# Opening phase of the projection: finer first loads of x and w, and a new order of the first eight accumulation groups

A Trainium2 kernel in raw Bass, reviewed for correctness before it was run.

## The reference

~~~python
import jax, jax.numpy as jnp
from jax import lax
import numpy as np
D_MODEL = 1024
BATCH = 1
SEQ = 1024
DEPTH = 1
A_W = D_MODEL // 2
CONV_A = 31
B_W = D_MODEL // 2
CONV_B = 3
C_HEADS = 8
C_HEAD_DIM = 64
C_W = C_HEADS * C_HEAD_DIM
Q_BLOCK = 128
M_HEADS = 4
M_HEAD_DIM = 64
M_W = M_HEADS * M_HEAD_DIM
MEM_LEN = 256
N_BRANCH = 4
ALPHA = (2.0 * DEPTH) ** 0.25
BETA = (8.0 * DEPTH) ** -0.25
LN_EPS = 1e-5
SPLITS = (
    2 * A_W, A_W,
    B_W, B_W, B_W, B_W,
    C_W, C_W, C_W, C_HEADS, C_W,
    M_W, M_W,
    N_BRANCH * D_MODEL,
)
IN_COLS = sum(SPLITS)
SPLIT_CUTS = tuple(int(c) for c in np.cumsum(SPLITS)[:-1])
kernel_name = 'hybrid_gated_conformer_shortconv_fox_memxattn'
def _layer_norm(x, g, b):
    xf = x.astype(jnp.float32)
    mu = jnp.mean(xf, axis=-1, keepdims=True)
    var = jnp.mean(jnp.square(xf - mu), axis=-1, keepdims=True)
    y = ((xf - mu) * lax.rsqrt(var + LN_EPS)).astype(x.dtype)
    return y * g + b
def _causal_dwconv(x, w):
    k_width, ch = w.shape
    return lax.conv_general_dilated(
        x, w[:, None, :].astype(x.dtype), window_strides=(1,),
        padding=[(k_width - 1, 0)],
        dimension_numbers=('NWC', 'WIO', 'NWC'),
        feature_group_count=ch)
def _forgetting_attention(q, k, v, logf):
    bsz, seq, heads, dh = q.shape
    scale = dh ** -0.5
    cum = jnp.cumsum(logf, axis=1).transpose(0, 2, 1)
    outs = []
    for i in range(seq // Q_BLOCK):
        q0, end = i * Q_BLOCK, (i + 1) * Q_BLOCK
        s = jnp.einsum('bqhd,bkhd->bhqk', q[:, q0:end], k[:, :end]).astype(jnp.float32) * scale
        decay = cum[:, :, q0:end, None] - cum[:, :, None, :end]
        q_pos = q0 + jnp.arange(Q_BLOCK)
        k_pos = jnp.arange(end)
        causal = q_pos[:, None] >= k_pos[None, :]
        s = jnp.where(causal, s + decay, -jnp.inf)
        p = jax.nn.softmax(s, axis=-1).astype(v.dtype)
        outs.append(jnp.einsum('bhqk,bkhd->bqhd', p, v[:, :end]))
    return jnp.concatenate(outs, axis=1)
def _cross_attention(q, k, v):
    dh = q.shape[-1]
    s = jnp.einsum('bshd,bmhd->bhsm', q, k).astype(jnp.float32) * (dh ** -0.5)
    p = jax.nn.softmax(s, axis=-1).astype(v.dtype)
    return jnp.einsum('bhsm,bmhd->bshd', p, v)
def setup_inputs(seed: int = 0) -> dict:
    key = jax.random.key(seed)
    ks = jax.random.split(key, 20)
    f32 = jnp.float32
    nrm = lambda k, shape, scale: jax.random.normal(k, shape, f32) * scale
    return {
        'x': nrm(ks[0], (BATCH, SEQ, D_MODEL), 1.0),
        'mem': nrm(ks[1], (BATCH, MEM_LEN, D_MODEL), 1.0),
        'w_in': nrm(ks[2], (DEPTH, D_MODEL, IN_COLS), D_MODEL ** -0.5),
        'b_forget': jax.random.uniform(ks[3], (DEPTH, C_HEADS), f32, 1.0, 5.0),
        'conv_a_w': nrm(ks[4], (DEPTH, CONV_A, A_W), CONV_A ** -0.5),
        'conv_a_b': nrm(ks[5], (DEPTH, A_W), 0.02),
        'ln_a_g': 1.0 + nrm(ks[6], (DEPTH, A_W), 0.05),
        'ln_a_b': nrm(ks[7], (DEPTH, A_W), 0.02),
        'conv_b_w': nrm(ks[8], (DEPTH, CONV_B, B_W), CONV_B ** -0.5),
        'w_kv_mem': nrm(ks[9], (DEPTH, D_MODEL, 2 * M_W), D_MODEL ** -0.5),
        'mem_ln_g': 1.0 + nrm(ks[10], (D_MODEL,), 0.05),
        'mem_ln_b': nrm(ks[11], (D_MODEL,), 0.02),
        'p_a': nrm(ks[12], (DEPTH, A_W, D_MODEL), BETA * A_W ** -0.5),
        'p_b': nrm(ks[13], (DEPTH, B_W, D_MODEL), BETA * B_W ** -0.5),
        'p_c': nrm(ks[14], (DEPTH, C_W, D_MODEL), BETA * C_W ** -0.5),
        'p_m': nrm(ks[15], (DEPTH, M_W, D_MODEL), BETA * M_W ** -0.5),
        'w_out': nrm(ks[16], (DEPTH, D_MODEL, D_MODEL), BETA * D_MODEL ** -0.5),
        'ln_g': 1.0 + nrm(ks[17], (DEPTH, D_MODEL), 0.05),
        'ln_b': nrm(ks[18], (DEPTH, D_MODEL), 0.02),
    }
def reference(x, mem, w_in, b_forget, conv_a_w, conv_a_b, ln_a_g, ln_a_b, conv_b_w,
              w_kv_mem, mem_ln_g, mem_ln_b, p_a, p_b, p_c, p_m, w_out, ln_g, ln_b):
    bsz, seq, _ = x.shape
    mem_n = _layer_norm(mem, mem_ln_g, mem_ln_b)
    for l in range(DEPTH):
        proj = x @ w_in[l]
        (a_glu, a_gate, b_h, b_b, b_c, b_gate, c_q, c_k, c_v, c_f, c_gate,
         m_q, m_gate, g) = jnp.split(proj, SPLIT_CUTS, axis=-1)
        a_u, a_v = jnp.split(a_glu, 2, axis=-1)
        a = _causal_dwconv(a_u * jax.nn.sigmoid(a_v), conv_a_w[l]) + conv_a_b[l]
        a = jax.nn.silu(_layer_norm(a, ln_a_g[l], ln_a_b[l]))
        y_a = (a * jax.nn.silu(a_gate)) @ p_a[l]
        hb = b_b * _causal_dwconv(b_c * b_h, conv_b_w[l])
        y_b = (hb * jax.nn.silu(b_gate)) @ p_b[l]
        q = c_q.reshape(bsz, seq, C_HEADS, C_HEAD_DIM)
        k = c_k.reshape(bsz, seq, C_HEADS, C_HEAD_DIM)
        v = c_v.reshape(bsz, seq, C_HEADS, C_HEAD_DIM)
        logf = jax.nn.log_sigmoid((c_f + b_forget[l]).astype(jnp.float32))
        o_c = _forgetting_attention(q, k, v, logf).reshape(bsz, seq, C_W)
        y_c = (o_c * jax.nn.silu(c_gate)) @ p_c[l]
        mk, mv = jnp.split(mem_n @ w_kv_mem[l], 2, axis=-1)
        o_m = _cross_attention(
            m_q.reshape(bsz, seq, M_HEADS, M_HEAD_DIM),
            mk.reshape(bsz, MEM_LEN, M_HEADS, M_HEAD_DIM),
            mv.reshape(bsz, MEM_LEN, M_HEADS, M_HEAD_DIM)).reshape(bsz, seq, M_W)
        y_m = (o_m * jax.nn.silu(m_gate)) @ p_m[l]
        gates = jax.nn.sigmoid(g.reshape(bsz, seq, N_BRANCH, D_MODEL))
        merged = (gates[:, :, 0] * y_a + gates[:, :, 1] * y_b
                  + gates[:, :, 2] * y_c + gates[:, :, 3] * y_m)
        out = merged @ w_out[l]
        x = _layer_norm(ALPHA * x + out, ln_g[l], ln_b[l])
    return x
_drawn_inputs = setup_inputs
def setup_inputs(seed=0):
    import zlib
    import numpy as np
    out = dict(_drawn_inputs(seed))
    spreads = {}
    factors = {'mem': 5.878,
     'b_forget': 188.16,
     'conv_a_b': 64.0,
     'ln_a_g': 200.0,
     'ln_a_b': 200.0,
     'w_kv_mem': 5.636,
     'mem_ln_g': 8.0,
     'mem_ln_b': 22.44,
     'p_m': 5.514,
     'ln_b': 2.909,
     'conv_a_w': 2.865,
     'conv_b_w': 8.0,
     'p_b': 8.0,
     'p_c': 64.0}
    for name, (base, spread) in spreads.items():
        noise = np.random.default_rng([zlib.crc32(name.encode()), seed]).standard_normal(out[name].shape)
        drawn = base * np.exp(spread * noise) if base else spread * noise
        out[name] = __import__('jax').numpy.asarray(drawn.astype(out[name].dtype))
    for name, factor in factors.items():
        out[name] = (out[name] * factor).astype(out[name].dtype)
    return out
~~~

## The kernel before

This version passed the check below.

Parts that the change does not touch are left out, as marked.

~~~python
from contextlib import ExitStack
import concourse.bass as bass
from concourse import mybir
F32 = mybir.dt.float32
F32R = mybir.dt.float32r
ACT = mybir.ActivationFunctionType
ALU = mybir.AluOpType
AX = mybir.AxisListType
P = 128
BIG = 1.0e30
def hybrid_mixer(nc, xT, x, mem, w_in, b_forget, conv_a_wT, conv_a_b, ln_a_g, ln_a_b, conv_b_wT,
                 w_kv_mem, mem_ln_g, mem_ln_b, p_a, p_b, p_c, p_m, w_out, ln_g, ln_b, out):
    D, T = xT.shape
    KT = D // P
    HALF = T // 2
    NT = T // P
    DT = D // P
    CONV_A, A_W = conv_a_wT.shape[1], conv_a_wT.shape[0]
    CONV_B, B_W = conv_b_wT.shape[1], conv_b_wT.shape[0]
    PAD_A, PAD_B = CONV_A - 1, CONV_B - 1
    HEADS = b_forget.shape[0]
    DH = 64
    C_W = HEADS * DH
    MEM = mem.shape[0]
    MT = MEM // P
    M_W = w_kv_mem.shape[1] // 2
    M_HEADS = M_W // DH
    CT = A_W // P
    MP = M_W // P
    QSCALE = DH ** -0.5
    ALPHA = 2.0 ** 0.25
    EPS = 1e-5
# ... lines 33 to 41 left out
    PAIRS = ([("a_v", 0), ("a_u", 0), ("a_v", 1), ("a_u", 1)]
             + [(name, i) for i in range(2) for name in ("b_c", "b_h", "b_gate", "b_b")]
             + [("g", i) for i in range(4 * DT // 2)] + [("a_gate", 0), ("a_gate", 1)])
    NP = len(PAIRS)
    G0 = 12
    AG0 = NP - 2
    ORDER = (1, 5, 6, 2, 7, 3, 4)
    SEQ = [(u, p) for u in range(2, NP) for p in ORDER]
    NQ = len(SEQ)
    SLOT_OF = {up: j for j, up in enumerate(SEQ)}
    RING = 5
    COPY_NO, SUM_NO, TANH_NO = {}, {}, {}
# ... lines 54 to 60 left out
    S_ADDS = [(u, s) for u in range(2, NP) for s in (1, 3, 2, 4)]
    S_NO = {us: n + 1 for n, us in enumerate(S_ADDS)}
    GATE_PAIRS = [u for u in range(NP) if PAIRS[u][0] == "g"]
    S_C = 3
    S_M = S_C + 4 * CT
    S_P = S_M + 1
    BR_A, BR_B, BR_C, BR_M = 0, 1, 2, 3
    P_TILES = ([(BR_A, dt) for dt in range(DT)] + [(BR_B, dt) for dt in range(DT)] + [(BR_C, 0), (BR_C, 1)]
               + [(BR_M, dt) for dt in range(DT)] + [(BR_C, dt) for dt in range(2, DT)])
    S_END = S_P + len(P_TILES)
    TILE = {S_P + n: bd for n, bd in enumerate(P_TILES)}
    S_OF = {bd: s for s, bd in TILE.items()}
    IN_M = 2 * DT
# ... lines 74 to 80 left out
    CONV_OPS = 2 * (CONV_A - 1)
    assert at == CONV_OPS * CT
    ADD_NO, ADDM_NO = {}, {}
# ... lines 84 to 88 left out
    BASE = (nc.sbuf_base + 63) // 64 * 64
    KB = 1024
    def at_(name, shape, dt, off):
        return nc.alloc_sbuf_tensor_at(name, shape, dt, offset=BASE + off)
    KH = KT // 2
# ... lines 94 to 106 left out
    WA = PAD_A + T
# ... lines 108 to 216 left out
    cum_dram = nc.dram_tensor("cum_scratch", [HEADS, T], F32, kind="Internal").ap()
    g_dram = nc.dram_tensor("gate_scratch", [4 * DT, P, T], F32, kind="Internal").ap()
    z_dram = nc.dram_tensor("z_scratch", [2 * CT, P, T], F32, kind="Internal").ap()
    ctx = ExitStack()
    with ctx:
        pj = ctx.enter_context(nc.psum_tensor("pj", [P, 4, HALF], F32))
        pt = ctx.enter_context(nc.psum_tensor("pt", [P, 2, HALF], F32))
        po = ctx.enter_context(nc.psum_tensor("po", [P, 2, HALF], F32))
        def bank(n):
            return pj[:, n, :] if n < 4 else pt[:, n - 4, :] if n < 6 else po[:, n - 6, :]
        def bank_x(u):
            return bank(3 * (u % 2))
        def bank_y(u):
            return bank(3 * (u % 2) + 1)
        def bank_z(u):
            return bank(3 * (u % 2) + 2)
        def sem(name):
            return ctx.enter_context(nc.semaphore(name))
        s_xr = {n: sem(f"x_block_loaded_{n}") for n in ("11a", "11b", "21", "12", "22")}
        s_wp0 = {n: sem(f"w_first_pair_loaded_{n}") for n in ("11", "12", "2")}
        s_wp1 = [sem(f"w_second_pair_loaded{n}") for n in range(2)]
        s_ehi = sem("first_w_hi_made")
        s_elo = sem("first_w_lo_made")
        s_grp = sem("first_half_accumulated")
        s_tanh0 = sem("first_tanh_made")
        s_wp = [sem(f"w_pair_loaded{i}") for i in range(2)]
        s_xbh = sem("x_block_hi_made")
        s_xbl = sem("x_block_lo_made")
        s_xbt = sem("x_block_sum_made")
        s_sadd = sem("w_sum_made")
# ... lines 247 to 351 left out
        F_STEPS = 9
        STK_HEAD = 3
        STK_PAIR = 2 * STK_HEAD
        X_M = 2 * CT + 2
        UNITS = 2 * NT
# ... lines 357 to 360 left out
        TB_HEAD = sum(len(batches(i)) for i in range(NT))
        TB_PAIR = 2 + 2 * TB_HEAD
        def tb_before(u):
            return 2 + (u // NT) * TB_HEAD + sum(len(batches(i)) for i in range(u % NT))
        PV_PAIR = 2 * (NT // 2)
        assert TB_PAIR % 2 == 0
        M_FILL = [(S_M, h, k, KT) for h in range(2) for k in range(KT)]
        M_FILL += [(s, h, k, CT) for s in range(S_P, S_P + IN_M) for h in range(2) for k in range(CT)]
        PER = len(M_FILL) // (2 * NT)
        assert PER * 2 * NT == len(M_FILL)
        M_ENDS, P_ENDS, M_SPLITS = {}, {}, {0: [S_M + 1]}
# ... lines 372 to 381 left out
        def pieces(nk):
            return slice(0, nk // 4 or 1), slice(nk // 4 or 1, nk)
        def raw_count(s_half, j):
            return 16 * (s_half + j // 2 + 1)
# ... lines 386 to 396 left out
        def _(sp):
            def load_w(s, j, src, nk):
                sp.wait_ge(s_wlo, 2 * (s - 1))
                sp.sem_inc(s_passed[1], 1)
                sp.dma_start(w_raw[:, j % 2, 0:nk, :], src).then_inc(s_wld[j % 2], 16)
            def wcols(c0):
                if not isinstance(c0, int):
                    c0 = sp.snap(c0)
                return w_in[:, bass.ds(c0, P)].rearrange("(k p) c -> p k c", p=P)
            xv = xT.rearrange("(k p) t -> p k t", p=P)
            def pair_src(u, k0, k1, c0, c1):
                name, i = PAIRS[u]
                c = col[name] + 2 * P * i
                return w_in[k0 * P:k1 * P, c + c0:c + c1].rearrange("(k p) c -> p k c", p=P)
            def load_pair(u):
                if u < 4:
                    sp.wait_ge(s_elo, 4 * (u - 1))
                else:
                    sp.wait_ge(s_rlo, max(SLOT_OF[u - 2, p] for p in ORDER) + 1)
                sp.dma_start(w_pair[u % 2][:, :, :], pair_src(u, 0, KT, 0, 2 * P)).then_inc(s_wp[u % 2], 16)
            sp.dma_start(r11[:, 0:2, :], xv[:, 0:2, 0:HALF]).then_inc(s_xr["11a"], 16)
            sp.dma_start(w_pair[0][:, 0:KH, 0:P], pair_src(0, 0, KH, 0, P)).then_inc(s_wp0["11"], 16)
            sp.dma_start(r11[:, 2:4, :], xv[:, 2:4, 0:HALF]).then_inc(s_xr["11b"], 16)
            sp.dma_start(w_pair[0][:, KH:KT, 0:P], pair_src(0, KH, KT, 0, P)).then_inc(s_wp0["12"], 16)
            sp.dma_start(r21[:, :, :], xv[:, KH:KT, 0:HALF]).then_inc(s_xr["21"], 16)
            sp.dma_start(w_pair[0][:, :, P:2 * P], pair_src(0, 0, KT, P, 2 * P)).then_inc(s_wp0["2"], 16)
            sp.dma_start(r12[:, :, :], xv[:, 0:KH, HALF:T]).then_inc(s_xr["12"], 16)
            for n in range(2):
                sp.dma_start(w_pair[1][:, :, n * P:(n + 1) * P],
                             pair_src(1, 0, KT, n * P, (n + 1) * P)).then_inc(s_wp1[n], 16)
            sp.dma_start(r22[:, :, :], xv[:, KH:KT, HALF:T]).then_inc(s_xr["22"], 16)
            for t, src in ((cwa[:, :, :], conv_a_wT.rearrange("(c p) k -> p c k", p=P)),
                           (cwb[:, :, :], conv_b_wT.rearrange("(c p) k -> p c k", p=P)),
                           (cab[:, :], conv_a_b),
                           (lag[:, :], ln_a_g),
                           (lab[:, :], ln_a_b)):
                sp.dma_start(t, src).then_inc(s_conp, 16)
            def store_z(u, home, z0, count):
                for n in range(2):
# ... lines 436 to 456 left out
            sp.wait_ge(s_as, CT)
            sp.dma_start(x12_raw[:, :, :], xv[:, 0:KH, HALF:T]).then_inc(s_x12, 16)
            sp.wait_ge(s_prod, SLOT_OF[NP - 1, 5] + 1)
            sp.dma_start(wkv[:, :, :], w_kv_mem.rearrange("(k p) c -> p k c", p=P)).then_inc(s_wkv, 16)
# ... lines 461 to 555 left out
                sp.dma_start(out[(NT - 1) * P:NT * P, h * HALF:(h + 1) * HALF],
                             y_tok[:, (NT - 1) % 2, h * HALF:(h + 1) * HALF]).then_inc(s_store[(NT - 1) % 2], 16)
            for i in range(2):
                sp.wait_ge(s_store[i], 16 * (NT // 2 + i))
        def first_w(e):
            if e < RING:
                return ring_hi[:, e, :, :], ring_lo[:, e, :, :]
            return first_hi[e - RING][:, :, :], first_lo[e - RING][:, :, :]
        def first_src(e):
            k0, c0 = e % 2 * KH, e // 2 % 2 * P
            return w_pair[e // 4][:, k0:k0 + KH, c0:c0 + P]
        @block.tensor
        def _(pe):
            w_of = {1: (xT_hi, xT_lo, 0, 0), 2: (xT_hi, xT_lo, 0, KH), 3: (xT_hi, xT_lo, 1, KH)}
            def x_block(p, k):
                if p in w_of:
                    hi, lo, h, k0 = w_of[p]
                    return hi[:, h, k0 + k, :], lo[:, h, k0 + k, :]
                n = {5: 0, 6: 1, 7: 2, 4: 3}[p]
                return t_hi[n][:, k, :], t_lo[n][:, k, :]
            def product(j):
                u, p = SEQ[j]
# ... lines 578 to 604 left out
                    dst = bank_x(u)
                elif p == 3:
                    pe.wait_ge(s_copy, COPY_NO[u, 5])
                    dst = bank_z(u)
                else:
                    pe.wait_ge(s_sum, SUM_NO[u, 7])
                    dst = bank_x(u)
                pe.wait_ge(s_rlo, j + 1)
                if u == 2 and p in (5, 6, 7, 4):
                    pe.wait_ge(s_xbl, {5: 6, 6: 7, 7: 8, 4: 9}[p])
                for k in range(KH):
                    hi, lo = x_block(p, k)
                    w_h, w_l = ring_hi[:, j % RING, k, :], ring_lo[:, j % RING, k, :]
                    nc.tensor.matmul(dst, w_h, hi, start=k == 0 and p in (1, 2, 5), stop=False, skip_group_check=True)
                    nc.tensor.matmul(dst, w_h, lo, start=False, stop=False, skip_group_check=True)
                    mm = nc.tensor.matmul(dst, w_l, hi, start=False, stop=k == KH - 1,
                                          skip_group_check=True)
                mm.then_inc(s_prod, 1)
            def channel_step(ct, done):
                for h in range(2):
                    for r in (ln_hi[ct % 2], ln_lo[ct % 2]):
                        mm = nc.tensor.matmul(po[:, h, :], ones_ln[:, :], r[:, h * HALF:(h + 1) * HALF],
                                              start=ct == 0 and r is ln_hi[0], stop=ct == CT - 1 and r is ln_lo[1])
                mm.then_inc(done, 1)
            for g in range(8):
                u, n, h = g // 2 % 2, g % 2, g // 4
                for k in range(KT):
                    e = 4 * u + 2 * n + k // KH
                    if h == 0 and k % KH == 0:
                        pe.wait_ge(s_elo, e + 1)
                    if g == 0 and k in (0, 2, KH):
                        pe.wait_ge(s_xbl, k // 2 + 1)
                    if g == 4 and k % KH == 0:
                        pe.wait_ge(s_xbl, 4 + k // KH)
                    w_h, w_l = first_w(e)
                    nc.tensor.matmul(bank(g), w_h[:, k % KH, :], xT_hi[:, h, k, :], start=k == 0, stop=False)
                    nc.tensor.matmul(bank(g), w_h[:, k % KH, :], xT_lo[:, h, k, :], start=False, stop=False)
                    mm = nc.tensor.matmul(bank(g), w_l[:, k % KH, :], xT_hi[:, h, k, :], start=False, stop=k == KT - 1)
                mm.then_inc(s_grp, 1)
            for j in range(NQ):
                for ct, (u, i) in enumerate(((AG0 - 4, 3), (AG0 - 4, 4), (AG0 - 3, 0), (AG0 - 3, 1))):
                    if here(j, u, i):
                        if ct == 0:
                            pe.wait_ge(s_cst, 3)
                        pe.wait_ge(s_lml, ct + 1)
                        channel_step(ct, s_lmm)
                for ct, (u, i) in enumerate(((AG0 - 2, 1), (AG0 - 2, 2), (AG0 - 1, 0), (AG0 - 1, 1))):
                    if here(j, u, i):
# ... lines 653 to 657 left out
            def hs(h):
                return slice(h * HALF, (h + 1) * HALF)
            def k_steps(s, j, h, k0, k1, bank, nk=KT):
                for k in range(k0, k1):
                    for e, piece in enumerate(pieces(nk)):
                        if h == 0 and k == piece.start:
                            pe.wait_ge(s_wlo, 2 * s + 1 + e)
                    hi, lo = xT_hi[:, h, k, :], xT_lo[:, h, k, :]
                    nc.tensor.matmul(pj[:, bank, :], w_hi[:, j % 2, k, :], hi, start=k == 0, stop=False)
                    nc.tensor.matmul(pj[:, bank, :], w_hi[:, j % 2, k, :], lo, start=False, stop=False)
                    mm = nc.tensor.matmul(pj[:, bank, :], w_lo[:, j % 2, k, :], hi, start=False, stop=k == nk - 1)
                if k1 == nk:
                    mm.then_inc(s_pj, 1)
            def p_steps(s, h, k0, k1, b):
                br, dt = TILE[s]
                hi, lo, z0 = z_tiles(br)
                nk = p_k(s)
                for k in range(k0, k1):
                    for e, piece in enumerate(pieces(nk)):
                        if h == 0 and k == piece.start:
                            pe.wait_ge(s_wlo, 2 * s + 1 + e)
                    if h == 0 and dt == 0:
                        pe.wait_ge(s_zl, z0 + k + 1)
                    nc.tensor.matmul(bank(b), w_hi[:, s % 2, k, :], hi[k][:, hs(h)], start=k == 0, stop=False)
                    nc.tensor.matmul(bank(b), w_hi[:, s % 2, k, :], lo[k][:, hs(h)], start=False, stop=False)
                    mm = nc.tensor.matmul(bank(b), w_lo[:, s % 2, k, :], hi[k][:, hs(h)], start=False,
                                          stop=k == nk - 1)
                if k1 == nk:
# ... lines 686 to 718 left out
            for h in range(2):
                for k in range(KT):
                    for r in (xT_hi, xT_lo):
                        mm = nc.tensor.matmul(po[:, h, :], wf_stack[:, k, :], r[:, h, k, :],
                                              start=k == 0 and r is xT_hi, stop=k == KT - 1 and r is xT_lo)
                mm.then_inc(s_f, 1)
            scores_ps = pj[:, 2:4, :].rearrange("p a b -> p (a b)")
            def scores(c, u):
# ... lines 727 to 731 left out
                L = max(i + 1, 2) * P
                parts = [(0, min(L, HALF))] + ([(HALF, max(L, HALF + 2 * P))] if L > HALF else [])
                for k0, k1 in parts:
                    nc.tensor.matmul(scores_ps[:, k0:k1], q_stack[:, a, i * P:(i + 1) * P],
                                     k_stack_hi[:, a, k0:k1], start=True, stop=False)
                    mm = nc.tensor.matmul(scores_ps[:, k0:k1], q_stack[:, a, i * P:(i + 1) * P],
                                          k_stack_lo[:, a, k0:k1], start=False, stop=True)
                mm.then_inc(s_s, 1)
            def turn(c, u):
# ... lines 741 to 743 left out
                for n, slots in enumerate(batches(i)):
                    x_ = tb_before(u) + n
                    pe.wait_ge(s_tlo, TB_PAIR * c + x_ - 1)
                    for q, slot in enumerate(slots):
                        kt = top - slot
                        mm = nc.tensor.transpose(pt[:, x_ % 2, q * P:(q + 1) * P],
                                                 probs[:, u % 2, kt * P:(kt + 1) * P], ident[:, :])
                    mm.then_inc(s_tb, 1)
# ... lines 752 to 821 left out
            with pe.Fori(0, CT - 1) as c:
                pair(c, False)
            pair(CT - 1, True)
            TB, PV, UN = TB_PAIR * CT, PV_PAIR * CT, UNITS * CT
            def mscores(w):
# ... lines 827 to 831 left out
                for a in range(2):
                    q = (q_stack, q_stack1)[m][:, a, i * P:(i + 1) * P]
                    o = pj[:, 2 + w % 2, a * MEM:(a + 1) * MEM]
                    nc.tensor.matmul(o, q, km_hi[:, 2 * m + a, :], start=True, stop=False)
                    mm = nc.tensor.matmul(o, q, km_lo[:, 2 * m + a, :], start=False, stop=True)
                mm.then_inc(s_s, 1)
            def mweigh(g):
                pe.wait_ge(s_tlo, TB + 2 * g + 2)
                pe.wait_ge(s_oadd, PV + 2 * g)
                for a in range(2):
                    for t in range(MT):
                        for r in (pT_hi, pT_lo):
                            mm = nc.tensor.matmul(
                                po[:, 0, a * 2 * P:(a + 1) * 2 * P],
                                vm_stack[:, t, 2 * (g // (NT // 2)) + a, :, :].rearrange("p a b -> p (a b)"),
# ... lines 847 to 851 left out
            for w in range(2 * NT):
# ... lines 853 to 855 left out
                for q in range(2 * MT):
                    mm = nc.tensor.transpose(pt[:, w % 2, q * P:(q + 1) * P],
                                             probs[:, w % 2, q * P:(q + 1) * P], ident[:, :])
                mm.then_inc(s_tb, 1)
# ... lines 860 to 874 left out
            def out_bank(n):
                return bank((n + 4) % 8)
            def out_step(n, k, part):
                tk, c = slice(n // 2 * P, (n // 2 + 1) * P), slice(n % 2 * HALF, (n % 2 + 1) * HALF)
                m_hi, o_hi = merged_hi[:, k, tk], wout_hi[k][:, c]
                m, o = ((m_hi, o_hi), (m_hi, wout_lo[k][:, c]), (merged_lo[:, k, tk], o_hi))[part]
                mm = nc.tensor.matmul(out_bank(n), m, o, start=k == 0 and part == 0, stop=k == KT - 1 and part == 2)
                if k == KT - 1 and part == 2:
                    mm.then_inc(s_out_pj, 1)
            for k in range(KT - 1):
                pe.wait_ge(s_gh, k + 1)
                pe.wait_ge(s_woh, k + 1)
                for part in range(3):
                    if part:
                        pe.wait_ge((s_wol, s_gl)[part - 1], k + 1)
                    for n in range(4):
                        out_step(n, k, part)
            pe.wait_ge(s_gh, KT)
            pe.wait_ge(s_woh, KT)
            pe.wait_ge(s_wol, KT)
            pe.wait_ge(s_gl, KT)
            for n in range(4):
                for part in range(3):
                    out_step(n, KT - 1, part)
            pe.wait_ge(s_pjfree, 2 * S_END)
            for n in range(4, 2 * NT):
                if n >= 8:
                    pe.wait_ge(s_yk, n - 7)
                for k in range(KT):
                    for part in range(3):
                        out_step(n, k, part)
        def w_src(u, p):
            a = w_pair[u % 2]
            if p == 5:
                return s1_w[:, :, :]
            k0, c0 = {1: (0, 0), 6: (0, 0), 2: (KH, 0), 3: (KH, 0), 7: (0, P), 4: (KH, P)}[p]
            return a[:, k0:k0 + KH, c0:c0 + P]
        SUM_IN = {5: 1, 6: 2, 7: 3, 3: 4}
        def w_count(u):
            return 16 * (u // 2)
        @block.scalar
        def _(act):
            def x_hi(n, dst, src):
                nc.scalar.activation(dst, src, ACT.Copy).then_inc(s_xbh, 1)
            def w_hi_make(j):
                u, p = SEQ[j]
                if j >= RING:
                    act.wait_ge(s_prod, j - RING + 1)
                else:
                    act.wait_ge(s_grp, 5 + j // 2)
                if p in SUM_IN:
                    act.wait_ge(s_sadd, S_NO[u, SUM_IN[p]])
                else:
                    act.wait_ge(s_wp[u % 2], w_count(u))
                nc.scalar.activation(ring_hi[:, j % RING, :, :], w_src(u, p), ACT.Copy).then_inc(s_rhi, 1)
            def copy(u, p):
                act.wait_ge(s_prod, SLOT_OF[u, p] + 1)
                if u > 2:
                    act.wait_ge(s_sum, SUM_NO[u - 1, {1: 2, 5: 7, 6: 3}[p]])
                dst, src = {1: (cp1, bank_x(u)), 5: (cp5, bank_z(u)), 6: (cp6, bank_x(u))}[p]
                nc.scalar.activation(dst[:, :], src, ACT.Copy).then_inc(s_copy, 1)
            def homes(u):
                name = PAIRS[u][0]
                if name == "g":
                    return slot[u % 2], slot[u % 2]
                return {"a_v": (slot[0], slot[0]), "b_gate": (slot[0], slot[3]),
                        "a_gate": (slot[u % 2], slot[2 if u == AG0 else 0])}[name]
            def tanh_first(u):
                src, dst = homes(u)
                if u == 6:
                    act.wait_ge(s_xbl, 9)
                if u == 10:
                    act.wait_ge(s_zst, 32)
                if u == AG0:
                    act.wait_ge(s_an, CT)
                if u == AG0 + 1:
                    act.wait_ge(s_zst, 16 * (CT + 2))
                act.wait_ge(s_sum, SUM_NO[u, 7])
                nc.scalar.activation(dst[:, 1, HALF:T], src[:, 1, HALF:T], ACT.Tanh, scale=0.5).then_inc(s_tanh, 1)
            def tanh_rest(u):
# ... lines 955 to 992 left out
                    act.wait_ge(s_as, ct - 1)
                nc.scalar.activation(slot[3][:, ct % 2, :], glu[:, ct, PAD_A:WA], ACT.Tanh, scale=0.5).then_inc(s_at, 1)
            def split_w(sh, j, nk=KT, free=True):
                act.wait_ge(s_wld[j % 2], raw_count(sh, j))
                if free:
                    act.wait_ge(s_pj, 4 * sh + 2 * j - 2)
                for k in pieces(nk):
                    nc.scalar.activation(w_hi[:, j % 2, k, :], w_raw[:, j % 2, k, :], ACT.Copy).then_inc(s_whi, 1)
            def first_hi_make(e):
                if e < 4:
                    act.wait_ge(s_wp0[("11", "12", "2", "2")[e]], 16)
                else:
                    act.wait_ge(s_wp1[e // 2 % 2], 16)
                nc.scalar.activation(first_w(e)[0], first_src(e), ACT.Copy).then_inc(s_ehi, 1)
            def first_tanh(g):
                act.wait_ge(s_grp, g + 1)
                nc.scalar.activation(slot[0][:, g % 2, g // 4 * HALF:(g // 4 + 1) * HALF], bank(g), ACT.Tanh,
                                     scale=0.5).then_inc(s_tanh0, 1)
            act.wait_ge(s_xr["11a"], 16)
            x_hi(1, xT_hi[:, 0, 0:2, :], r11[:, 0:2, :])
            first_hi_make(0)
            act.wait_ge(s_xr["11b"], 16)
            x_hi(2, xT_hi[:, 0, 2:4, :], r11[:, 2:4, :])
            first_hi_make(1)
            act.wait_ge(s_xr["21"], 16)
            x_hi(3, xT_hi[:, 0, KH:KT, :], r21[:, :, :])
            first_hi_make(2)
            first_hi_make(3)
            act.wait_ge(s_xr["12"], 16)
            x_hi(4, xT_hi[:, 1, 0:KH, :], r12[:, :, :])
            for e in range(4, 8):
                first_hi_make(e)
            act.wait_ge(s_xr["22"], 16)
            x_hi(5, xT_hi[:, 1, KH:KT, :], r22[:, :, :])
            first_tanh(0)
            act.wait_ge(s_xbt, 1)
            x_hi(6, t_hi[0][:, :, :], r11[:, :, :])
            act.wait_ge(s_xbt, 2)
            x_hi(7, t_hi[1][:, :, :], t2_raw[:, :, :])
            act.wait_ge(s_xbt, 3)
            x_hi(8, t_hi[2][:, :, :], r12[:, :, :])
            first_tanh(1)
            act.wait_ge(s_xbt, 4)
            act.wait_ge(s_xbl, 5)
            x_hi(9, t_hi[3][:, :, :], r21[:, :, :])
            first_tanh(4)
            w_hi_make(0)
            w_hi_make(1)
            first_tanh(5)
            for j in range(2, RING):
                w_hi_make(j)
            for u in range(2, NP):
                name, pair_i = PAIRS[u]
                for i, p in enumerate(ORDER):
# ... lines 1047 to 1076 left out
                    if (u, i) == (AG0 + 1, 2):
                        act.wait_ge(s_rlo, NQ)
                        split_w(0, 0, free=False)
                    if (u, i) == (AG0 + 1, 5):
                        act.wait_ge(s_x12, 16)
                        act.wait_ge(s_sg, 2 * 2 + 2)
                        act.wait_ge(s_xfree[0], NP // 2 - 1)
                        nc.scalar.activation(xT_hi[:, 1, 0:KH, :], x12_raw[:, :, :], ACT.Copy).then_inc(s_x12h, 1)
                    if p == 3 and (u, p) in TANH_NO:
                        tanh_first(u)
                    if p == 4 and (u, p) in TANH_NO:
                        tanh_rest(u)
                    if p == 4 and name == "b_c":
                        act.wait_ge(s_prod, j + 1)
                        act.wait_ge(s_sum, SUM_NO[u, 3])
                        nc.scalar.activation(slot[0][:, 1, 0:HALF], bank_x(u), ACT.Copy).then_inc(s_xfree[0], 1)
            def evac_half(s, bank, h, func, scale):
                act.wait_ge(s_pj, 2 * s + h + 1)
                if h == 0:
                    act.wait_ge(s_pjfree, 2 * s)
                nc.scalar.activation(xt[:, h * HALF:(h + 1) * HALF], pj[:, bank, :], func, scale=scale).then_inc(s_xt, 1)
            act.wait_ge(s_wf, 16)
            act.wait_ge(s_wfs, 1)
            nc.scalar.activation(wf_stack[:, :, 0:HEADS], wf_raw[:, :, :], ACT.Copy).then_inc(s_fa, 1)
            split_w(0, 1, free=False)
            act.wait_ge(s_ms, MT)
            act.wait_ge(s_fix, 1)
# ... lines 1104 to 1127 left out
            def raw_half(s, h, dst, scale):
                act.wait_ge(s_pj, 2 * s + h + 1)
                nc.scalar.activation(dst[:, h * HALF:(h + 1) * HALF], pj[:, h, :], ACT.Copy,
                                     scale=scale).then_inc(s_pjfree, 1)
            def out_shift(a, n, count, first=False):
                b, o = DH * a, DH * (1 - a)
                act.wait_ge(s_pv, count + 1)
# ... lines 1135 to 1217 left out
            TB, PV, UN = TB_PAIR * CT, PV_PAIR * CT, UNITS * CT
# ... lines 1219 to 1307 left out
        def _(pool):
# ... lines 1309 to 1340 left out
            for e in range(8):
                pool.wait_ge(s_ehi, e + 1)
                nc.gpsimd.tensor_tensor(first_w(e)[1], first_src(e), first_w(e)[0], ALU.subtract).then_inc(s_elo, 1)
            for u in range(2, NP):
                for p in ORDER:
# ... lines 1346 to 1411 left out
        def _(dve):
            def hs(h):
                return slice(h * HALF, (h + 1) * HALF)
            def sum_home(u):
                name = PAIRS[u][0]
# ... lines 1417 to 1420 left out
            def result(u, p):
# ... lines 1422 to 1445 left out
                nc.vector.tensor_tensor(out_, in0, in1, ALU.add).then_inc(s_sum, 1)
            def x_lo(n, dst, src, hi):
                dve.wait_ge(s_xbh, n)
                nc.vector.tensor_tensor(dst, src, hi, ALU.subtract).then_inc(s_xbl, 1)
            def glu_part(u, part):
                n0 = 2 * PAIRS[u][1]
                dst = glu[:, n0:n0 + 2, PAD_A:WA]
                dve.wait_ge(s_tanh, TANH_NO[u - 1, 4])
                if part == 0:
                    dve.wait_ge(s_sum, SUM_NO[u, 3])
                    nc.vector.scalar_tensor_tensor(out=dst[:, 0, :], in0=slot[0][:, 0, :], scalar=1.0, in1=slot[1][:, 0, :],
                                                   op0=ALU.add, op1=ALU.mult).then_inc(s_glu, 1)
                elif part == 1:
                    dve.wait_ge(s_sum, SUM_NO[u, 7])
                    nc.vector.scalar_tensor_tensor(out=dst[:, 1, HALF:T], in0=slot[0][:, 1, HALF:T], scalar=1.0,
# ... lines 1461 to 1466 left out
            def conv_op(ct, k):
# ... lines 1468 to 1476 left out
                nc.vector.scalar_tensor_tensor(out=acc if n < PAD_A else src, in0=src, scalar=cwa[:, ct, n:n + 1], in1=acc,
                                               op0=ALU.mult, op1=ALU.add).then_inc(s_conv, 1)
            def silu_gate(u, part):
                src = sum_home(u)
                th = slot[3] if PAIRS[u][0] == "b_gate" else slot[2 if u == AG0 else 0]
                dve.wait_ge(s_tanh, TANH_NO[u, 4])
                if part == 0:
                    dve.wait_ge(s_sum, SUM_NO[u, 3])
                    nc.vector.scalar_tensor_tensor(out=src[:, 0, :], in0=th[:, 0, :], scalar=1.0, in1=src[:, 0, :],
                                                   op0=ALU.add, op1=ALU.mult).then_inc(s_sg, 1)
                elif part == 1:
                    nc.vector.scalar_tensor_tensor(out=src[:, 1, HALF:T], in0=th[:, 1, HALF:T], scalar=1.0,
                                                   in1=src[:, 1, HALF:T], op0=ALU.add, op1=ALU.mult).then_inc(s_sg, 1)
# ... lines 1490 to 1496 left out
                if n == 0:
                    dve.wait_ge(s_as, CT)
                    dve.wait_ge(s_sg, 2 * gate_no + 1)
                else:
                    dve.wait_ge(s_sg, 2 * gate_no + 2)
                    dve.wait_ge(s_xfree[u % 2], u // 2)
                nc.vector.scalar_tensor_tensor(out=dst, in0=dst, scalar=0.25, in1=glu[:, 2 * (u - AG0) + n, PAD_A:WA],
                                               op0=ALU.mult, op1=ALU.mult).then_inc(s_zs, 1)
            nc.vector.memset(eps[:, :], EPS).then_inc(s_fix, 1)
            x_lo(1, xT_lo[:, 0, 0:2, :], r11[:, 0:2, :], xT_hi[:, 0, 0:2, :])
            x_lo(2, xT_lo[:, 0, 2:4, :], r11[:, 2:4, :], xT_hi[:, 0, 2:4, :])
            x_lo(3, xT_lo[:, 0, KH:KT, :], r21[:, :, :], xT_hi[:, 0, KH:KT, :])
            x_lo(4, xT_lo[:, 1, 0:KH, :], r12[:, :, :], xT_hi[:, 1, 0:KH, :])
            dve.wait_ge(s_xbl, 2)
            nc.vector.tensor_tensor(r11[:, :, :], r12[:, :, :], r11[:, :, :], ALU.subtract).then_inc(s_xbt, 1)
            x_lo(5, xT_lo[:, 1, KH:KT, :], r22[:, :, :], xT_hi[:, 1, KH:KT, :])
            dve.wait_ge(s_xbt, 1)
            nc.vector.tensor_tensor(t2_raw[:, :, :], r22[:, :, :], r11[:, :, :], ALU.subtract).then_inc(s_xbt, 1)
            dve.wait_ge(s_xbl, 4)
            nc.vector.tensor_tensor(r12[:, :, :], r22[:, :, :], r12[:, :, :], ALU.subtract).then_inc(s_xbt, 1)
            dve.wait_ge(s_xbt, 2)
            nc.vector.tensor_tensor(r21[:, :, :], r21[:, :, :], t2_raw[:, :, :], ALU.subtract).then_inc(s_xbt, 1)
            x_lo(6, t_lo[0][:, :, :], r11[:, :, :], t_hi[0][:, :, :])
            for ct in range(CT):
                nc.vector.memset(glu[:, ct, 0:PAD_A], 0.0).then_inc(s_pad, 1)
            def first_glu(g):
                h = g // 4
                dve.wait_ge(s_grp, g + 1)
                dve.wait_ge(s_tanh0, 2 * h + g % 2 + 1)
                nc.vector.scalar_tensor_tensor(out=glu[:, g % 2, PAD_A + h * HALF:PAD_A + (h + 1) * HALF],
                                               in0=slot[0][:, g % 2, h * HALF:(h + 1) * HALF], scalar=1.0, in1=bank(g),
                                               op0=ALU.add, op1=ALU.mult).then_inc(s_glu, 1)
            first_glu(2)
            dve.wait_ge(s_xbt, 4)
            x_lo(7, t_lo[1][:, :, :], t2_raw[:, :, :], t_hi[1][:, :, :])
            first_glu(3)
            x_lo(8, t_lo[2][:, :, :], r12[:, :, :], t_hi[2][:, :, :])
            x_lo(9, t_lo[3][:, :, :], r21[:, :, :], t_hi[3][:, :, :])
            dve.wait_ge(s_conp, 16 * 5)
            nc.vector.tensor_scalar(cwa[:, :, :], cwa[:, :, :], 0.5, None, ALU.mult).then_inc(s_cwa, 1)
            first_glu(6)
            first_glu(7)
            for u in range(2, NP):
                name, pair_i = PAIRS[u]
                before = PAIRS[u - 1][0]
                for i, p in enumerate(ORDER):
                    j = SLOT_OF[u, p]
# ... lines 1544 to 1571 left out
                    if before == "b_gate" and i < 2:
                        for part in ((2, 0), (1,))[i]:
                            silu_gate(u - 1, part)
                    if name == "b_b" and p == 7:
                        dve.wait_ge(s_sum, SUM_NO[u, 7])
# ... lines 1577 to 1618 left out
                    if u == AG0 - 1 and i >= 3:
                        dve.wait_ge(s_sd, 1)
                        c = slice((i - 3) * 2 * P, (i - 2) * 2 * P)
                        nc.vector.reciprocal(slot[2][:, 1, c], slot[2][:, 0, c]).then_inc(s_rs, 1)
                    if u == AG0 and i < CT:
# ... lines 1624 to 1632 left out
                    if u == AG0 + 1 and i < 2:
                        for part in ((2, 0), (1,))[i]:
                            silu_gate(u - 1, part)
                        a_z(u - 1, i)
                    if (u, i) == (AG0 + 1, 4):
                        nc.vector.memset(wf_stack[:, :, :].bitcast(mybir.dt.uint32), 0).then_inc(s_wfs, 1)
                    if (u, i) == (AG0 + 1, 6):
                        dve.wait_ge(s_x12h, 1)
                        nc.vector.tensor_tensor(xT_lo[:, 1, 0:KH, :], x12_raw[:, :, :], xT_hi[:, 1, 0:KH, :],
                                                ALU.subtract).then_inc(s_x12l, 1)
            for part in (2, 0, 1):
# ... lines 1644 to 1838 left out
            TB, PV, UN = TB_PAIR * CT, PV_PAIR * CT, UNITS * CT
# ... lines 1840 to 1944 left out
            for t in range(NT):
# ... lines 1946 to 1967 left out
                for part in ((hs(0), hs(1)) if t == NT - 1 else (slice(0, D),)):
                    nc.vector.scalar_tensor_tensor(out=y_tok[:, q, part], in0=y_tok[:, q, part], scalar=rinv[:, q, 0:1],
                                                   in1=lnb_b[:, part], op0=ALU.mult, op1=ALU.add).then_inc(s_yo, 1)
def kernel(**inputs):
    import numpy as np
# ... lines 1973 to 1989 left out
    args = {name: nc.dram_tensor(f"in_{name}", a.shape, F32, kind="ExternalInput").ap() for name, a in arrays.items()}
    out = nc.dram_tensor("out_y", x.shape, F32, kind="ExternalOutput").ap()
# ... lines 1992 to 1995 left out
~~~

## The change

The change aims to start TensorE earlier. The first x block arrives in four pieces and the second in two, the first two weight pairs arrive as eight quarter blocks, and each piece has its own load semaphore. Groups 0 to 3 first accumulate the upper half of the contraction across four PSUM banks and then the lower half, so the first matmuls need only a little data. Within each half the hi·hi products run first, then hi·lo, then lo·hi, so TensorE waits for each split only when it is used.

~~~diff
--- before.py
+++ after.py
@@ -231,11 +231,12 @@
         def bank_z(u):
             return bank(3 * (u % 2) + 2)
         def sem(name):
             return ctx.enter_context(nc.semaphore(name))
-        s_xr = {n: sem(f"x_block_loaded_{n}") for n in ("11a", "11b", "21", "12", "22")}
-        s_wp0 = {n: sem(f"w_first_pair_loaded_{n}") for n in ("11", "12", "2")}
-        s_wp1 = [sem(f"w_second_pair_loaded{n}") for n in range(2)]
+        s_x11 = [sem(f"x_block_11_loaded_{k}") for k in range(KH)]
+        s_x21 = [sem(f"x_block_21_loaded_{n}") for n in range(2)]
+        s_xr = {n: sem(f"x_block_loaded_{n}") for n in ("12", "22")}
+        s_we = [sem(f"first_w_loaded_{e}") for e in range(8)]
         s_ehi = sem("first_w_hi_made")
         s_elo = sem("first_w_lo_made")
         s_grp = sem("first_half_accumulated")
         s_tanh0 = sem("first_tanh_made")
@@ -409,22 +410,32 @@
                 c = col[name] + 2 * P * i
                 return w_in[k0 * P:k1 * P, c + c0:c + c1].rearrange("(k p) c -> p k c", p=P)
             def load_pair(u):
                 if u < 4:
-                    sp.wait_ge(s_elo, 4 * (u - 1))
+                    sp.wait_ge(s_elo, 2 + 2 * u)
                 else:
                     sp.wait_ge(s_rlo, max(SLOT_OF[u - 2, p] for p in ORDER) + 1)
                 sp.dma_start(w_pair[u % 2][:, :, :], pair_src(u, 0, KT, 0, 2 * P)).then_inc(s_wp[u % 2], 16)
-            sp.dma_start(r11[:, 0:2, :], xv[:, 0:2, 0:HALF]).then_inc(s_xr["11a"], 16)
-            sp.dma_start(w_pair[0][:, 0:KH, 0:P], pair_src(0, 0, KH, 0, P)).then_inc(s_wp0["11"], 16)
-            sp.dma_start(r11[:, 2:4, :], xv[:, 2:4, 0:HALF]).then_inc(s_xr["11b"], 16)
-            sp.dma_start(w_pair[0][:, KH:KT, 0:P], pair_src(0, KH, KT, 0, P)).then_inc(s_wp0["12"], 16)
-            sp.dma_start(r21[:, :, :], xv[:, KH:KT, 0:HALF]).then_inc(s_xr["21"], 16)
-            sp.dma_start(w_pair[0][:, :, P:2 * P], pair_src(0, 0, KT, P, 2 * P)).then_inc(s_wp0["2"], 16)
+            def load_first(e):
+                u, n, k0 = e // 2 % 2, e % 2, e // 4 * KH
+                sp.dma_start(w_pair[u][:, k0:k0 + KH, n * P:(n + 1) * P],
+                             pair_src(u, k0, k0 + KH, n * P, (n + 1) * P)).then_inc(s_we[e], 16)
+            def load_x11(k):
+                sp.dma_start(r11[:, k, :], xv[:, k, 0:HALF]).then_inc(s_x11[k], 16)
+            def load_x21(n):
+                sp.dma_start(r21[:, 2 * n:2 * n + 2, :], xv[:, KH + 2 * n:KH + 2 * n + 2, 0:HALF]).then_inc(s_x21[n], 16)
+            load_x11(0)
+            load_first(0)
+            for k in range(1, KH):
+                load_x11(k)
+            for e in range(1, 4):
+                load_first(e)
+            load_x21(0)
+            load_first(4)
+            load_x21(1)
+            for e in range(5, 8):
+                load_first(e)
             sp.dma_start(r12[:, :, :], xv[:, 0:KH, HALF:T]).then_inc(s_xr["12"], 16)
-            for n in range(2):
-                sp.dma_start(w_pair[1][:, :, n * P:(n + 1) * P],
-                             pair_src(1, 0, KT, n * P, (n + 1) * P)).then_inc(s_wp1[n], 16)
             sp.dma_start(r22[:, :, :], xv[:, KH:KT, HALF:T]).then_inc(s_xr["22"], 16)
             for t, src in ((cwa[:, :, :], conv_a_wT.rearrange("(c p) k -> p c k", p=P)),
                            (cwb[:, :, :], conv_b_wT.rearrange("(c p) k -> p c k", p=P)),
                            (cab[:, :], conv_a_b),
@@ -561,10 +572,10 @@
             if e < RING:
                 return ring_hi[:, e, :, :], ring_lo[:, e, :, :]
             return first_hi[e - RING][:, :, :], first_lo[e - RING][:, :, :]
         def first_src(e):
-            k0, c0 = e % 2 * KH, e // 2 % 2 * P
-            return w_pair[e // 4][:, k0:k0 + KH, c0:c0 + P]
+            k0, c0 = e // 4 * KH, e % 2 * P
+            return w_pair[e // 2 % 2][:, k0:k0 + KH, c0:c0 + P]
         @block.tensor
         def _(pe):
             w_of = {1: (xT_hi, xT_lo, 0, 0), 2: (xT_hi, xT_lo, 0, KH), 3: (xT_hi, xT_lo, 1, KH)}
             def x_block(p, k):
@@ -610,9 +621,9 @@
                     pe.wait_ge(s_sum, SUM_NO[u, 7])
                     dst = bank_x(u)
                 pe.wait_ge(s_rlo, j + 1)
                 if u == 2 and p in (5, 6, 7, 4):
-                    pe.wait_ge(s_xbl, {5: 6, 6: 7, 7: 8, 4: 9}[p])
+                    pe.wait_ge(s_xbl, {5: 9, 6: 10, 7: 11, 4: 12}[p])
                 for k in range(KH):
                     hi, lo = x_block(p, k)
                     w_h, w_l = ring_hi[:, j % RING, k, :], ring_lo[:, j % RING, k, :]
                     nc.tensor.matmul(dst, w_h, hi, start=k == 0 and p in (1, 2, 5), stop=False, skip_group_check=True)
@@ -625,23 +636,32 @@
                     for r in (ln_hi[ct % 2], ln_lo[ct % 2]):
                         mm = nc.tensor.matmul(po[:, h, :], ones_ln[:, :], r[:, h * HALF:(h + 1) * HALF],
                                               start=ct == 0 and r is ln_hi[0], stop=ct == CT - 1 and r is ln_lo[1])
                 mm.then_inc(done, 1)
-            for g in range(8):
-                u, n, h = g // 2 % 2, g % 2, g // 4
-                for k in range(KT):
-                    e = 4 * u + 2 * n + k // KH
-                    if h == 0 and k % KH == 0:
-                        pe.wait_ge(s_elo, e + 1)
-                    if g == 0 and k in (0, 2, KH):
-                        pe.wait_ge(s_xbl, k // 2 + 1)
-                    if g == 4 and k % KH == 0:
-                        pe.wait_ge(s_xbl, 4 + k // KH)
-                    w_h, w_l = first_w(e)
-                    nc.tensor.matmul(bank(g), w_h[:, k % KH, :], xT_hi[:, h, k, :], start=k == 0, stop=False)
-                    nc.tensor.matmul(bank(g), w_h[:, k % KH, :], xT_lo[:, h, k, :], start=False, stop=False)
-                    mm = nc.tensor.matmul(bank(g), w_l[:, k % KH, :], xT_hi[:, h, k, :], start=False, stop=k == KT - 1)
-                mm.then_inc(s_grp, 1)
+            def first_half(g, q):
+                h, e = g // 4, g % 4 + 4 * q
+                w_h, w_l = first_w(e)
+                for w, x, part in ((w_h, xT_hi, 0), (w_h, xT_lo, 1), (w_l, xT_hi, 2)):
+                    for k in range(KH):
+                        if h == 0 and k == 0 and part != 1:
+                            pe.wait_ge((s_ehi, s_elo)[part // 2], e + 1)
+                        if g == 0 and q == 0 and part < 2:
+                            pe.wait_ge((s_xbh, s_xbl)[part], k + 1)
+                        if g == 0 and q == 1 and part < 2 and k % 2 == 0:
+                            pe.wait_ge((s_xbh, s_xbl)[part], KH + k // 2 + 1)
+                        if g == 4 and k == 0 and part < 2:
+                            pe.wait_ge((s_xbh, s_xbl)[part], KH + 3 + q)
+                        mm = nc.tensor.matmul(bank(g), w[:, k, :], x[:, h, KH * q + k, :],
+                                              start=q == 0 and part == 0 and k == 0,
+                                              stop=q == 1 and part == 2 and k == KH - 1)
+                if q == 1:
+                    mm.then_inc(s_grp, 1)
+            for q in range(2):
+                for g in range(4):
+                    first_half(g, q)
+            for g in range(4, 8):
+                for q in range(2):
+                    first_half(g, q)
             for j in range(NQ):
                 for ct, (u, i) in enumerate(((AG0 - 4, 3), (AG0 - 4, 4), (AG0 - 3, 0), (AG0 - 3, 1))):
                     if here(j, u, i):
                         if ct == 0:
@@ -920,9 +940,9 @@
                 u, p = SEQ[j]
                 if j >= RING:
                     act.wait_ge(s_prod, j - RING + 1)
                 else:
-                    act.wait_ge(s_grp, 5 + j // 2)
+                    act.wait_ge(s_grp, 5 + j % 4)
                 if p in SUM_IN:
                     act.wait_ge(s_sadd, S_NO[u, SUM_IN[p]])
                 else:
                     act.wait_ge(s_wp[u % 2], w_count(u))
@@ -941,9 +961,9 @@
                         "a_gate": (slot[u % 2], slot[2 if u == AG0 else 0])}[name]
             def tanh_first(u):
                 src, dst = homes(u)
                 if u == 6:
-                    act.wait_ge(s_xbl, 9)
+                    act.wait_ge(s_xbl, 12)
                 if u == 10:
                     act.wait_ge(s_zst, 32)
                 if u == AG0:
                     act.wait_ge(s_an, CT)
@@ -998,44 +1018,42 @@
                     act.wait_ge(s_pj, 4 * sh + 2 * j - 2)
                 for k in pieces(nk):
                     nc.scalar.activation(w_hi[:, j % 2, k, :], w_raw[:, j % 2, k, :], ACT.Copy).then_inc(s_whi, 1)
             def first_hi_make(e):
-                if e < 4:
-                    act.wait_ge(s_wp0[("11", "12", "2", "2")[e]], 16)
-                else:
-                    act.wait_ge(s_wp1[e // 2 % 2], 16)
+                act.wait_ge(s_we[e], 16)
                 nc.scalar.activation(first_w(e)[0], first_src(e), ACT.Copy).then_inc(s_ehi, 1)
             def first_tanh(g):
                 act.wait_ge(s_grp, g + 1)
                 nc.scalar.activation(slot[0][:, g % 2, g // 4 * HALF:(g // 4 + 1) * HALF], bank(g), ACT.Tanh,
                                      scale=0.5).then_inc(s_tanh0, 1)
-            act.wait_ge(s_xr["11a"], 16)
-            x_hi(1, xT_hi[:, 0, 0:2, :], r11[:, 0:2, :])
-            first_hi_make(0)
-            act.wait_ge(s_xr["11b"], 16)
-            x_hi(2, xT_hi[:, 0, 2:4, :], r11[:, 2:4, :])
-            first_hi_make(1)
-            act.wait_ge(s_xr["21"], 16)
-            x_hi(3, xT_hi[:, 0, KH:KT, :], r21[:, :, :])
-            first_hi_make(2)
-            first_hi_make(3)
+            for k in range(KH):
+                act.wait_ge(s_x11[k], 16)
+                x_hi(k + 1, xT_hi[:, 0, k, :], r11[:, k, :])
+                if k == 0:
+                    first_hi_make(0)
+            for e in range(1, 4):
+                first_hi_make(e)
+            for n in range(2):
+                act.wait_ge(s_x21[n], 16)
+                x_hi(KH + n + 1, xT_hi[:, 0, KH + 2 * n:KH + 2 * n + 2, :], r21[:, 2 * n:2 * n + 2, :])
+                first_hi_make(4 + n)
+            for e in range(6, 8):
+                first_hi_make(e)
             act.wait_ge(s_xr["12"], 16)
-            x_hi(4, xT_hi[:, 1, 0:KH, :], r12[:, :, :])
-            for e in range(4, 8):
-                first_hi_make(e)
+            x_hi(7, xT_hi[:, 1, 0:KH, :], r12[:, :, :])
             act.wait_ge(s_xr["22"], 16)
-            x_hi(5, xT_hi[:, 1, KH:KT, :], r22[:, :, :])
+            x_hi(8, xT_hi[:, 1, KH:KT, :], r22[:, :, :])
             first_tanh(0)
             act.wait_ge(s_xbt, 1)
-            x_hi(6, t_hi[0][:, :, :], r11[:, :, :])
+            x_hi(9, t_hi[0][:, :, :], r11[:, :, :])
             act.wait_ge(s_xbt, 2)
-            x_hi(7, t_hi[1][:, :, :], t2_raw[:, :, :])
+            x_hi(10, t_hi[1][:, :, :], t2_raw[:, :, :])
             act.wait_ge(s_xbt, 3)
-            x_hi(8, t_hi[2][:, :, :], r12[:, :, :])
+            x_hi(11, t_hi[2][:, :, :], r12[:, :, :])
             first_tanh(1)
             act.wait_ge(s_xbt, 4)
-            act.wait_ge(s_xbl, 5)
-            x_hi(9, t_hi[3][:, :, :], r21[:, :, :])
+            act.wait_ge(s_xbl, 8)
+            x_hi(12, t_hi[3][:, :, :], r21[:, :, :])
             first_tanh(4)
             w_hi_make(0)
             w_hi_make(1)
             first_tanh(5)
@@ -1502,22 +1520,24 @@
                     dve.wait_ge(s_xfree[u % 2], u // 2)
                 nc.vector.scalar_tensor_tensor(out=dst, in0=dst, scalar=0.25, in1=glu[:, 2 * (u - AG0) + n, PAD_A:WA],
                                                op0=ALU.mult, op1=ALU.mult).then_inc(s_zs, 1)
             nc.vector.memset(eps[:, :], EPS).then_inc(s_fix, 1)
-            x_lo(1, xT_lo[:, 0, 0:2, :], r11[:, 0:2, :], xT_hi[:, 0, 0:2, :])
-            x_lo(2, xT_lo[:, 0, 2:4, :], r11[:, 2:4, :], xT_hi[:, 0, 2:4, :])
-            x_lo(3, xT_lo[:, 0, KH:KT, :], r21[:, :, :], xT_hi[:, 0, KH:KT, :])
-            x_lo(4, xT_lo[:, 1, 0:KH, :], r12[:, :, :], xT_hi[:, 1, 0:KH, :])
-            dve.wait_ge(s_xbl, 2)
+            for k in range(KH):
+                x_lo(k + 1, xT_lo[:, 0, k, :], r11[:, k, :], xT_hi[:, 0, k, :])
+            for n in range(2):
+                k = slice(KH + 2 * n, KH + 2 * n + 2)
+                x_lo(KH + n + 1, xT_lo[:, 0, k, :], r21[:, 2 * n:2 * n + 2, :], xT_hi[:, 0, k, :])
+            x_lo(7, xT_lo[:, 1, 0:KH, :], r12[:, :, :], xT_hi[:, 1, 0:KH, :])
+            dve.wait_ge(s_xbl, 4)
             nc.vector.tensor_tensor(r11[:, :, :], r12[:, :, :], r11[:, :, :], ALU.subtract).then_inc(s_xbt, 1)
-            x_lo(5, xT_lo[:, 1, KH:KT, :], r22[:, :, :], xT_hi[:, 1, KH:KT, :])
+            x_lo(8, xT_lo[:, 1, KH:KT, :], r22[:, :, :], xT_hi[:, 1, KH:KT, :])
             dve.wait_ge(s_xbt, 1)
             nc.vector.tensor_tensor(t2_raw[:, :, :], r22[:, :, :], r11[:, :, :], ALU.subtract).then_inc(s_xbt, 1)
-            dve.wait_ge(s_xbl, 4)
+            dve.wait_ge(s_xbl, 7)
             nc.vector.tensor_tensor(r12[:, :, :], r22[:, :, :], r12[:, :, :], ALU.subtract).then_inc(s_xbt, 1)
             dve.wait_ge(s_xbt, 2)
             nc.vector.tensor_tensor(r21[:, :, :], r21[:, :, :], t2_raw[:, :, :], ALU.subtract).then_inc(s_xbt, 1)
-            x_lo(6, t_lo[0][:, :, :], r11[:, :, :], t_hi[0][:, :, :])
+            x_lo(9, t_lo[0][:, :, :], r11[:, :, :], t_hi[0][:, :, :])
             for ct in range(CT):
                 nc.vector.memset(glu[:, ct, 0:PAD_A], 0.0).then_inc(s_pad, 1)
             def first_glu(g):
                 h = g // 4
@@ -1527,12 +1547,12 @@
                                                in0=slot[0][:, g % 2, h * HALF:(h + 1) * HALF], scalar=1.0, in1=bank(g),
                                                op0=ALU.add, op1=ALU.mult).then_inc(s_glu, 1)
             first_glu(2)
             dve.wait_ge(s_xbt, 4)
-            x_lo(7, t_lo[1][:, :, :], t2_raw[:, :, :], t_hi[1][:, :, :])
+            x_lo(10, t_lo[1][:, :, :], t2_raw[:, :, :], t_hi[1][:, :, :])
             first_glu(3)
-            x_lo(8, t_lo[2][:, :, :], r12[:, :, :], t_hi[2][:, :, :])
-            x_lo(9, t_lo[3][:, :, :], r21[:, :, :], t_hi[3][:, :, :])
+            x_lo(11, t_lo[2][:, :, :], r12[:, :, :], t_hi[2][:, :, :])
+            x_lo(12, t_lo[3][:, :, :], r21[:, :, :], t_hi[3][:, :, :])
             dve.wait_ge(s_conp, 16 * 5)
             nc.vector.tensor_scalar(cwa[:, :, :], cwa[:, :, :], 0.5, None, ALU.mult).then_inc(s_cwa, 1)
             first_glu(6)
             first_glu(7)
~~~

## The check

The check is the build for the chip, then a run in the instruction-level simulator with its race detector on. The run must end, and the outputs must be finite and agree with the reference within bounds. The ways it can end:

A. it passes
B. a data race: two accesses to the same memory (SBUF, PSUM or DRAM) that nothing orders, a PSUM bank conflict among them
C. a semaphore race: a wait that different increments can meet, or an increment or clear that is not ordered with a wait and can change what the wait sees
D. deadlock or hang: instructions wait on each other for ever, whether the build finds the cycle, the simulator stops, or the run times out
E. NaN or inf turns up in an output or on the way
F. wrong values: finite, but they differ from the reference by more than the check allows
G. a read of memory that was never written or still holds another tile's data, or an access out of bounds
H. the build refuses the kernel: no space, an operand or instruction that the hardware rules do not allow, or a check of the builder such as low-precision accumulation
I. the chip stops the program with an error

## The review, before the run

Here KT = 8, KH = 4 and HALF = 512.

**Weight numbering.** The new index is e = 4q + 2u + n. `load_first` uses `u, n, k0 = e // 2 % 2, e % 2, e // 4 * KH`. `first_src` decodes the same way, and `first_half` takes `e = g % 4 + 4 * q`. All three agree. `first_w` is unchanged, with e 0 to 4 in the ring and 5 to 7 in `first_hi`/`first_lo`.

**Reuse of `w_pair`.** Pair 0 is e = 0, 1, 4, 5 and pair 1 is e = 2, 3, 6, 7. `sp.wait_ge(s_elo, 2 + 2 * u)` gives 6 for u = 2 and 8 for u = 3. Pool makes the lows in order of e and waits `s_ehi` first, so ScalarE's reads are covered too.

**Reuse of ring slots.** The last readers of slots 0, 1, 2, 3, 4 are groups 4, 5, 6, 7, 4. `5 + j % 4` gives 5, 6, 7, 8, 5, which is exact; the old `j // 2` would be wrong for the new numbering. `first_hi[0..2]` now end at groups 5, 6, 7 instead of 6, 7, 7. An undisplayed wait for their reuse would therefore still be strong enough.

**x counts.** `s_xbh` and `s_xbl` now run 1–4 (x11), 5–6 (x21), 7 (x12), 8 (x22) and 9–12 (sums).
- Group 0, q = 0 waits k + 1 for each k.
- Group 0, q = 1 waits 5 at k = 0 and 6 at k = 2, matching two-slab pieces.
- Group 4 waits `KH + 3 + q`, which is 7 and 8.
- `product` maps 5, 6, 7, 4 to 9, 10, 11, 12, and `tanh_first` moved from 9 to 12.
- Part 2 reads `xT_hi`, already waited for in part 0, and waits `s_elo`.

Each counter has one producing engine, so no other increment can meet a wait.

**In-place x sums on VectorE.**
- `r11` is overwritten after `s_xbl` 4. Its ScalarE readers are covered because each `x_lo` waits `s_xbh`.
- `r12` is loaded before `x_lo(7)` can run, and overwritten after `s_xbl` 7 and `s_xbt` 1.
- `r21` is overwritten after `s_xbt` 2, with `s_xbl` 7 already covering `x_lo(5)` and `x_lo(6)`.
- `x_hi(12)` waits `s_xbl` 8, which stands for the old 5.

**PSUM.** Groups 0 to 3 stay open together, one 2 KiB bank each. The Trainium skill's PSUM page says a starting matmul clears written bits only in its own bank and quadrants, so partial sums survive. Each group has one start (q = 0, part 0, k = 0) and one stop (q = 1, part 2, k = 3). `s_grp` rises only at q = 1, in order 1 to 8, so `first_tanh` and `first_glu` keep their meaning. `out_step` already interleaves banks without `skip_group_check`.

**Deadlock.** ScalarE's opening list up to `x_hi(8)` waits only on loads that SP issues without waiting. Groups 0 to 7 need nothing beyond `s_xbh`/`s_xbl` 8 and `s_elo` 8. `w_hi_make(1)` now waits `s_grp` 6 before `first_tanh(5)`, but group 5 and later do not wait for that tanh. `x_hi(9)` needs `s_xbt` 1, which comes after `x_lo(7)`, so there is no cycle.

**Shapes and numerics.** `r11[:, k, :]`, `xv[:, k, 0:HALF]` and `xT_hi[:, 0, k, :]` are all [128, 512]. The same products are summed, only in another fp32 order. Every slab is written before it is read.

**Build.** There are six more semaphores (16 instead of 10). The limit is the 256 on the core, of which some are reserved, and the visible names suggest room.

**Least trust.** The renumbering of `s_xbl` deserves the least trust. A wait in the omitted code that still used an old count would now be too weak and would show up as a race over reused x buffers. All visible waits were moved, the far-off `tanh_first` among them, and the removed names `s_wp0` and `s_wp1` have no visible use left.

Chances: A 88%, B 5%, C 1%, D 2%, E 0.5%, F 1%, G 1%, H 1%, I 0.5%.

Forecast: A

## The result

The version passed the check. It also gave the right result on a Trainium2 chip.

## Which parts matter

Each of these was run through the same check:

- the change without its part at lines 614 to 643 (from `pe.wait_ge(s_xbl, {5: 6, 6: 7, 7: 8, 4: 9}[p])`) of the kernel before: failed with a data race ("RaceCondition: Single-core race (core 0) / READ(xT_hi_49) without proper synchronization with prior op WRITE(xT_hi_49) which is Activation instruction #3, but this READ is only synchronized with Activation instructions through #2. / Prior Instruction I-6628 : ACT Activation wait:S[x_block_11_loaded_1]>=16 out=[dt.float32r@xT_hi_49_set+512:[[8192, 128], [1, 512]]] in=[dt.float32@r11_73_set+512:[[2048, 128], [1, 512]], 0, 1, 0] func=ActivationFunctionType.Copy  update:S[x_block_hi_made]++1")

## Why

The change renumbers three things at once: the x pieces counted on `s_xbh` and `s_xbl`, the weight quarters counted on `s_ehi` and `s_elo`, and the groups that last read each ring slot. It holds because every displayed wait follows its own new numbering.

**x pieces, group 0.** The x11 block now lands as four slabs, counts 1 to 4. TensorE waits `pe.wait_ge((s_xbh, s_xbl)[part], k + 1)` for each k of the first half. In the second half it waits `KH + k // 2 + 1` at even k, because x21 lands as two pieces of two slabs. Part 2 reads `xT_hi` again, already waited for in part 0 on the same queue. Groups 1 to 3 follow on that queue and need no further x wait.

**The run that decides this.** With lines 614 to 643 left as they were, the check found a data race.
- For group 0 the old loop waits for x only at `k in (0, 2, KH)`, so at k = 1 it reads a slab that nothing orders.
- The report shows this. The prior write waits on `x_block_11_loaded_1` and lands at `xT_hi_49_set+512`, which is slab 1 of 512 columns.
- "Only synchronized … through #2" can be counted out. ScalarE's opening operations are `x_hi(1)`, `first_hi_make(0)`, then `x_hi(2)`. The old wait `s_elo` 1 reaches #2 through Pool's wait on `s_ehi`, and #3 is the missing slab.

That variant also kept the old map `{5: 6, 6: 7, 7: 8, 4: 9}` in `product`, and the old `e = 4 * u + 2 * n + k // KH`, which would pair x with the wrong weight quarter. The race was reported first, so the run says nothing about either.

**Refill of `w_pair`.** Pair 0 is now e = 0, 1, 4, 5. Pool makes the lows in order of e, so `sp.wait_ge(s_elo, 2 + 2 * u)` at u = 2 waits for 6, the end of e = 5. The old `4 * (u - 1)` gives 4, and the load could overwrite quarters 4 and 5 while they were still being split (not run).

**Refill of the ring.** Slots 0 to 3 are last read by groups 4 to 7, and slot 4 by group 4. `5 + j % 4` gives 5, 6, 7, 8, 5. The old `5 + j // 2` would let j = 1 overwrite slot 1 at count 5, although group 5 still reads it (not run).

**PSUM.** Groups 0 to 3 stay open together, but `bank(g)` gives each its own bank. The start flag is set once per group, by `start=q == 0 and part == 0 and k == 0`, and since each group has its own bank, no start clears another group's written bits. A start repeated at q = 1 would have discarded the first half of the sum (not run). `s_grp` rises only at q = 1, so the tanh and GLU readers still see finished groups.

**In-place x sums.** VectorE overwrites `r11` only after `dve.wait_ge(s_xbl, 4)`, and `r12` after 7. Each `x_lo` first waits `s_xbh`, so ScalarE's reads are finished as well. The later users moved too: `{5: 9, 6: 10, 7: 11, 4: 12}` and `act.wait_ge(s_xbl, 12)` in `tanh_first`.

**Not settled.** Only one part was left out in a run, and its report names one missing wait, so that the other new counts are needed rests on reading. Waits in the omitted lines are covered only by the pass of the whole. Nothing shown says whether the kernel became faster.

## On a chip

This version also gave the right result on a Trainium2 chip, so correctness there is shown for that run; timing is not shown. The Trainium skill's "DMA: Bandwidth & Descriptors" page says two loads in flight on one semaphore can satisfy a wait early, and the code gives each of the new first loads its own semaphore, waited to 16.

## The review in hindsight

The forecast was right. The step that the run with the old loop bears on was the trace of the x counts: "Group 0, q = 0 waits k + 1 for each k" and "Group 0, q = 1 waits 5 at k = 0 and 6 at k = 2, matching two-slab pieces." That run raced at the first of these places, on slab 1, so the review had checked a wait that is needed. The exact counts for the ring and for `load_pair` were also worked out with numbers.

The review named the renumbering of `s_xbl` as the place of least trust. It spoke of a stale count in the omitted code, which would "show up as a race over reused x buffers"; no run tested that. The race that appeared, with the displayed loop left old, was of another kind: it was on the first fill of `xT_hi`, a read not ordered after the write that produces the data. The missing wait was one inside the loop, at k = 1, where the old loop has no x wait at all. Both are visible in the old condition `k in (0, 2, KH)` set against four separate slab loads.

## What to carry to other kernels

When a load or a split is cut into finer pieces, recount every wait on its counter and check that some wait covers each piece before its first read. Here the consumer's old loop waited at every second slab of the first half, and the run with it kept failed as a data race on the slab in between. In this race report the offset and the semaphore name of the prior write identify the unguarded piece.
